# Rotation of the PSUM accumulation banks, PE waits before reusing a bank, and order of weight splits and accumulator reads per slot

A Trainium2 kernel in raw Bass, reviewed for correctness before it was run.

## The reference

~~~python
import jax, jax.numpy as jnp
from jax import lax
import numpy as np
D_MODEL = 1024
BATCH = 1
SEQ = 2048
DEPTH = 1
MIX_WIDTH = D_MODEL
WIDTH_A = MIX_WIDTH // 2
WIDTH_B = MIX_WIDTH - WIDTH_A
HEADS_A = 4
HEAD_DIM_A = WIDTH_A // HEADS_A
GROUPS_B = 4
CHUNK = 128
CONV_K = 3
PLE_DIM = 256
EPS = 1e-6
SPLITS = [WIDTH_A, WIDTH_A, WIDTH_A, WIDTH_B, WIDTH_B, WIDTH_B, WIDTH_B]
PROJ_WIDTH = sum(SPLITS)
kernel_name = "hybrid_sgu_shortconv_ple_trunk"
def rmsnorm(x, g):
    xf = x.astype(jnp.float32)
    y = xf * lax.rsqrt(jnp.mean(xf * xf, axis=-1, keepdims=True) + EPS)
    return (y * g.astype(jnp.float32)).astype(x.dtype)
def layernorm(x, g, b):
    xf = x.astype(jnp.float32)
    mu = jnp.mean(xf, axis=-1, keepdims=True)
    xc = xf - mu
    var = jnp.mean(xc * xc, axis=-1, keepdims=True)
    y = xc * lax.rsqrt(var + EPS)
    return (y * g.astype(jnp.float32) + b.astype(jnp.float32)).astype(x.dtype)
def spatial_gating(u, v, ln_g, ln_b, w_s, b_s):
    bsz, s_len, _ = v.shape
    n_chunks = s_len // CHUNK
    v = layernorm(v, ln_g, ln_b)
    vh = v.reshape(bsz, n_chunks, CHUNK, HEADS_A, HEAD_DIM_A)
    mask = jnp.tril(jnp.ones((CHUNK, CHUNK), dtype=w_s.dtype))
    ws = w_s * mask[None]
    mixed = jnp.einsum('hts,bnshd->bnthd', ws, vh)
    mixed = mixed + jnp.transpose(b_s)[None, None, :, :, None]
    return u * mixed.reshape(bsz, s_len, WIDTH_A)
def gated_short_conv(h, gate_b, gate_c, conv_w):
    s_len = h.shape[1]
    xc = gate_c * h
    xp = jnp.pad(xc, ((0, 0), (CONV_K - 1, 0), (0, 0)))
    y = xp[:, 0:s_len] * conv_w[:, 0]
    for k in range(1, CONV_K):
        y = y + xp[:, k:k + s_len] * conv_w[:, k]
    return gate_b * y
def setup_inputs(seed: int = 0) -> dict:
    key = jax.random.key(seed)
    ks = jax.random.split(key, 16)
    f32 = jnp.float32
    x = jax.random.normal(ks[0], (BATCH, SEQ, D_MODEL), f32)
    p = jax.random.normal(ks[1], (DEPTH, BATCH, SEQ, PLE_DIM), f32)
    norm_g = 1.0 + 0.02 * jax.random.normal(ks[2], (DEPTH, D_MODEL), f32)
    w_in = jax.random.normal(ks[3], (DEPTH, D_MODEL, PROJ_WIDTH), f32) * D_MODEL ** -0.5
    ln_v_g = 1.0 + 0.02 * jax.random.normal(ks[4], (DEPTH, WIDTH_A), f32)
    ln_v_b = 0.02 * jax.random.normal(ks[5], (DEPTH, WIDTH_A), f32)
    w_s = 0.5 * jax.random.normal(ks[6], (DEPTH, HEADS_A, CHUNK, CHUNK), f32) * CHUNK ** -0.5
    b_s = 1.0 + 0.1 * jax.random.normal(ks[7], (DEPTH, HEADS_A, CHUNK), f32)
    conv_w = jax.random.normal(ks[8], (DEPTH, WIDTH_B, CONV_K), f32) * CONV_K ** -0.5
    w_out = jax.random.normal(ks[9], (DEPTH, MIX_WIDTH, D_MODEL), f32) * MIX_WIDTH ** -0.5
    ple_norm_g = 1.0 + 0.02 * jax.random.normal(ks[10], (DEPTH, D_MODEL), f32)
    w_ple_gate = jax.random.normal(ks[11], (DEPTH, D_MODEL, D_MODEL), f32) * D_MODEL ** -0.5
    w_ple_proj = 0.5 * jax.random.normal(ks[12], (DEPTH, PLE_DIM, D_MODEL), f32) * PLE_DIM ** -0.5
    final_g = 1.0 + 0.02 * jax.random.normal(ks[13], (D_MODEL,), f32)
    return {"x": x, "p": p, "norm_g": norm_g, "w_in": w_in, "ln_v_g": ln_v_g,
            "ln_v_b": ln_v_b, "w_s": w_s, "b_s": b_s, "conv_w": conv_w,
            "w_out": w_out, "ple_norm_g": ple_norm_g, "w_ple_gate": w_ple_gate,
            "w_ple_proj": w_ple_proj, "final_g": final_g}
def reference(x, p, norm_g, w_in, ln_v_g, ln_v_b, w_s, b_s, conv_w, w_out,
              ple_norm_g, w_ple_gate, w_ple_proj, final_g):
    split_idx = list(np.cumsum(SPLITS)[:-1])
    for i in range(DEPTH):
        hn = rmsnorm(x, norm_g[i])
        proj = hn @ w_in[i]
        u_a, v_a, z_a, h_b, gb, gc, z_b = jnp.split(proj, split_idx, axis=-1)
        out_a = spatial_gating(u_a, v_a, ln_v_g[i], ln_v_b[i], w_s[i], b_s[i]) * jax.nn.silu(z_a)
        out_b = gated_short_conv(h_b, gb, gc, conv_w[i]) * jax.nn.silu(z_b)
        x = x + jnp.concatenate([out_a, out_b], axis=-1) @ w_out[i]
        gate = jax.nn.sigmoid(rmsnorm(x, ple_norm_g[i]) @ w_ple_gate[i])
        x = x + gate * (p[i] @ w_ple_proj[i])
    return rmsnorm(x, final_g)
_drawn_inputs = setup_inputs
def setup_inputs(seed=0):
    import zlib
    import numpy as np
    out = dict(_drawn_inputs(seed))
    spreads = {}
    factors = {'norm_g': 3.172,
     'ln_v_g': 64.0,
     'ln_v_b': 64.0,
     'ple_norm_g': 64.0,
     'final_g': 7.519,
     'p': 7.726,
     'b_s': 5.361,
     'w_ple_gate': 8.0,
     'w_ple_proj': 7.731}
    for name, (base, spread) in spreads.items():
        noise = np.random.default_rng([zlib.crc32(name.encode()), seed]).standard_normal(out[name].shape)
        drawn = base * np.exp(spread * noise) if base else spread * noise
        out[name] = __import__('jax').numpy.asarray(drawn.astype(out[name].dtype))
    for name, factor in factors.items():
        out[name] = (out[name] * factor).astype(out[name].dtype)
    return out
~~~

## The kernel before

This version passed the check below.

Parts that the change does not touch are left out, as marked.

~~~python
from contextlib import ExitStack
import concourse.bass as bass
from concourse import mybir
P = 128
HALF = 512
F32 = mybir.dt.float32
F32R = mybir.dt.float32r
I32 = mybir.dt.int32
BF16 = mybir.dt.bfloat16
ALU = mybir.AluOpType
ACT = mybir.ActivationFunctionType
EPS = 1e-6
RSQRT_MAGIC = 0x5F3759DF
NEWTON_ROUNDS = 3
V0, T0, O0, G0, UNITS = 0, 4, 28, 36, 46
Q = 4 * UNITS
PARTS = ("z_a", "u", "h", "gate_c", "gate_b", "z_b")
O_CHUNKS = ((4, 5), (6, 7), (0, 1), (2, 3))
def unit_kind(u):
    if u < T0:
        return "V", 0, u
    if u < O0:
        return "T", (u - T0) // 6, (u - T0) % 6
    if u < G0:
        return "O", (u - O0) // 4, (u - O0) % 4
    half, part = divmod(u - G0, 5)
    return ("P", half, 0) if part == 0 else ("G", half, part - 1)
READERS = (["act"] * 4 + ["dve", "dve", "act", "dve", "dve", "dve"] * 4 + ["dve"] * 8 + ["act"] * 16)
ACC_BANKS = 6
ACT_READS = READERS.count("act")
DVE_READS = READERS.count("dve")
def acc_index(u, tile):
    kind, a, part = unit_kind(u)
    if kind == "V":
        return tile
    if kind == "T":
        return u
    if kind == "O":
        return 28 + 4 * a + tile
    return 36 + 8 * a + (4 if kind == "G" else 0) + tile
def reads_through(n):
    return READERS[:n + 1].count(READERS[n])
JOBS_AFTER = {
    27: [("mix", 0, 0), ("mix", 1, 0)],
    28: [("mix", 2, 0), ("mix", 3, 0)],
    29: [("xt", 0, 0), ("xt", 0, 1)],
    30: [("pt", 0, 0), ("pt", 1, 0)],
    31: [("xt", 1, 0), ("xt", 1, 1)],
    32: [("x1t", 0, 0), ("x1t", 1, 0)],
    33: [("x1t", 2, 0), ("x1t", 3, 0)],
    36: [("x1t", 0, 1), ("x1t", 1, 1)],
    37: [("x1t", 2, 1), ("x1t", 3, 1)],
# ... lines 53 to 55 left out
JOBS = sum(len(v) for v in JOBS_AFTER.values())
PRO_JOBS = 10
def jobs_of(last):
    return [(u, job) for u in sorted(JOBS_AFTER) for job in JOBS_AFTER[u] if not (last and job[0] == "xt")]
def build(nc, x, p, norm_g, w_in, ln_v_g, ln_v_b, w_s, b_s, conv_w, w_out, ple_norm_g, w_ple_gate,
          w_ple_proj, final_g, out):
# ... lines 62 to 65 left out
    KC = d // P
    TILES = HALF // P
    BLOCKS = seq // HALF
    KP = ple // P
# ... lines 70 to 80 left out
    with ExitStack() as ctx:
        def sb(name, shape, dt):
            return ctx.enter_context(nc.sbuf_tensor(name, shape, dt))
        def sem(name):
            return ctx.enter_context(nc.semaphore(name))
# ... lines 86 to 128 left out
        acc = ctx.enter_context(nc.psum_tensor("acc", [P, ACC_BANKS, HALF], F32))
        small = ctx.enter_context(nc.psum_tensor("small", [P, 2, HALF], F32))
# ... lines 131 to 166 left out
        VEC_PRO, VEC_BLOCK = 23, 92
        EVENTS_PRO, EVENTS = 2, 5
# ... lines 169 to 186 left out
        def quarter(b, u, tile=3):
            return b * Q + 4 * u + tile + 1
        def event(b, e):
            return b * EVENTS + EVENTS_PRO + e + 1
        def over_blocks(eng, body):
# ... lines 192 to 195 left out
        def _(sp):
            def load_w(b, u):
                if not (isinstance(b, int) and b == 0 and u < 2):
                    sp.wait_ge(w_lo_ready, b * UNITS + u - 1)
                sp.dma_start(w_view(w_raw, u), w_source(u)).then_inc(w_landed[u % 2], 16)
            sp.sem_inc(out_stored, 16 * TILES)
# ... lines 202 to 207 left out
            sp.dma_start(uz[:, 0, :].rearrange("t (h s) -> t h s", h=heads),
                         w_s[0].rearrange("h t s -> t h s")).then_inc(const_landed, 16)
            sp.dma_start(uz[:, 1, :], b_s.rearrange("l h t -> l (h t)").to_broadcast([P, heads * P])).then_inc(const_landed, 16)
            load_w(0, 2)
            with nc.allow_non_contiguous_dma(reason="a few hundred parameters, once"):
# ... lines 213 to 218 left out
            for u in range(4, 8):
                load_w(0, u)
            def body(b, last):
                for u in range(8, UNITS if last else UNITS + 8):
                    load_w(b, u)
# ... lines 224 to 232 left out
                    if u in (31, 33) and not last:
                        i = 2 if u == 31 else 3
                        sp.wait_ge(xt_done, b * 8 + 8 + 2 * (i - 1))
                        sp.dma_start(x_in[:, i % 2, :], x_tiles[b + 1, i]).then_inc(x_in_landed[i % 2], 16)
# ... lines 237 to 242 left out
        def _(pool):
# ... lines 244 to 253 left out
            pool.wait_ge(const_landed, 16 * 7)
            wsn = uz[:, 0, :].rearrange("t (h s) -> t h s", h=heads)
            pool.affine_select(out=wsn, in_=wsn, compare_op=ALU.is_ge, fill=0.0, base=0,
                               pattern=[[0, heads], [-1, P]], channel_multiplier=1).then_inc(masked, 1)
        @block.tensor
        def _(pe):
            def product(ps, left_hi, left_lo, right_hi, right_lo, first, last):
                pe.matmul(ps, left_hi, right_hi, start=first, stop=False)
                pe.matmul(ps, left_hi, right_lo, start=False, stop=False)
                return pe.matmul(ps, left_lo, right_hi, start=False, stop=last)
            def wait_bank(b, n):
                if n >= ACC_BANKS:
                    m = n - ACC_BANKS
                    if READERS[m] == "act":
                        pe.wait_ge(acc_read_act, b * ACT_READS + ACT_READS + reads_through(m))
                    else:
                        pe.wait_ge(acc_read_dve, b * DVE_READS + reads_through(m))
                else:
                    m = max(i for i in range(len(READERS)) if i % ACC_BANKS == n)
                    pe.wait_ge(acc_read_act, b * ACT_READS + reads_through(m))
            def unit(b, u, tiles=range(TILES)):
                kind, a, part = unit_kind(u)
                pe.wait_ge(w_lo_ready, b * UNITS + u + 1)
                hi, lo = w_view(w_hi, u), w_view(w_lo, u)
                if kind == "T":
                    n = acc_index(u, 0)
                    wait_bank(b, n)
                    for k in range(KC):
                        ins = product(acc[:, n % ACC_BANKS, :], hi[:, k, :], lo[:, k, :],
                                      hn_hi[:, k, :], hn_lo[:, k, :], k == 0, k == KC - 1)
                        if k % 2:
                            ins.then_inc(quarters, 1)
                    return
                left_hi, left_lo, k0, first, last = {
                    "V": (hn_hi, hn_lo, 2 * part, part == 0, part == 3),
                    "O": (mix_hi, mix_lo, O_CHUNKS[part][0], part == 0, part == 3),
                    "P": (pt_hi, pt_lo, 0, True, True),
                    "G": (x1_hi, x1_lo, 2 * part, part == 0, part == 3),
                }[kind]
                for i in tiles:
                    n = acc_index(u, i)
                    if first:
                        wait_bank(b, n)
                    for kk in range(2):
                        k, t = k0 + kk, slice(i * P, (i + 1) * P)
                        ins = product(acc[:, n % ACC_BANKS, :], left_hi[:, k, t], left_lo[:, k, t],
                                      hi[:, kk, :], lo[:, kk, :], first and kk == 0, last and kk == 1)
                    ins.then_inc(quarters, 1)
            def transposes(bank, sources, done):
                for n, s in enumerate(sources):
                    ins = pe.transpose(small[:, bank, n * P:(n + 1) * P], s, ident[:, :])
                ins.then_inc(done, 1)
            def first_xt(i):
                pe.wait_ge(xn_ready, i + 1)
                for half in range(2):
                    if i:
                        pe.wait_ge(small_read, 2 * i + half - 1)
                    transposes(half, [x_res[:, i, (4 * half + k) * P:(4 * half + k + 1) * P] for k in range(4)], xt_done)
            def first_v(i):
                pe.wait_ge(small_read, 2 * i + 2)
                unit(0, 0, (i,))
            pe.wait_ge(ident_ready, 1)
            first_xt(0)
            first_xt(1)
# ... lines 318 to 322 left out
            first_v(3)
            pe.wait_ge(masked, 1)
            transposes(0, [uz[:, 0, h * P:(h + 1) * P] for h in range(heads)], wst_done)
            pe.wait_ge(small_read, 9)
            pe.matmul(small[:, 1, :], ones_r[:, :], wst_hi[:, :, :], start=True, stop=False)
            pe.matmul(small[:, 1, :], ones_r[:, :], wst_lo[:, :, :], start=False, stop=True).then_inc(wst_done, 1)
            def body(b, last):
                index = {job: n for n, (_, job) in enumerate(jobs_of(last))}
                def small_count(job):
                    return b * JOBS + PRO_JOBS + index[job] + 1
                for u in range(1, UNITS if last else UNITS + 1):
                    if u == UNITS:
                        pe.wait_ge(small_read, b * JOBS + PRO_JOBS + JOBS)
                        unit(b + 1, 0)
                        continue
                    kind, a, part = unit_kind(u)
                    if kind == "O" and a == 0:
                        pe.wait_ge(branch_lo_ready, b * 8 + 2 * (part + 1))
                    if kind == "P" and a == 0:
                        pe.wait_ge(small_read, small_count(("pt", 1, 0)))
                    if kind == "G" and a == 0 and part in (0, 2):
                        pe.wait_ge(small_read, small_count(("x1t", 3, part // 2)))
                    unit(b, u)
                    for job in JOBS_AFTER.get(u, ()):
                        if job not in index:
                            continue
                        what, i, half = job
                        n = index[job]
                        pe.wait_ge(small_read, b * JOBS + PRO_JOBS + n - 1)
                        if what == "mix":
                            pe.wait_ge(v_lo_ready, b * TILES + TILES)
                            for c in range(TILES):
                                hs = slice(i * P, (i + 1) * P)
                                ins = product(small[:, n % 2, c * P:(c + 1) * P], x1_hi[:, c, hs], x1_lo[:, c, hs],
                                              wst_hi[:, i, :], wst_lo[:, i, :], True, True)
                            ins.then_inc(mix_done, 1)
                        elif what == "xt":
                            pe.wait_ge(xn_ready, b * TILES + TILES + i + 1)
                            xt_bank = n % 2
                            transposes(xt_bank, [x_in[:, i % 2, (4 * half + k) * P:(4 * half + k + 1) * P]
                                                 for k in range(4)], xt_done)
                        elif what == "pt":
                            pe.wait_ge(p_landed, b * 16 + 16)
                            transposes(n % 2, [p_nat[:, t, i * P:(i + 1) * P] for t in range(TILES)], pt_done)
                        else:
                            pe.wait_ge(acc_read_dve, b * DVE_READS + reads_through(28 + 4 * half + i))
                            transposes(n % 2, [x_res[:, i, (4 * half + k) * P:(4 * half + k + 1) * P]
                                               for k in range(4)], x1t_done)
            over_blocks(pe, body)
        @block.scalar
        def _(act):
            act.sem_inc(acc_read_act, ACT_READS)
            def sigmoid_table():
                act.activation(warm[:, 1:2], warm[:, 0:1], ACT.Sigmoid)
            def split_hi(b, u):
                act.wait_ge(w_landed[u % 2], (b * (UNITS // 2) + u // 2 + 1) * 16)
                if not (isinstance(b, int) and b == 0 and u < 2):
                    act.wait_ge(quarters, b * Q + 4 * (u - 1))
                if unit_kind(u % UNITS)[0] == "G":
                    k = 2 * unit_kind(u)[2]
                    for kk in range(2):
                        ins = act.activation(w_view(w_hi, u)[:, kk, :], w_view(w_raw, u)[:, kk, :], ACT.Copy,
                                             scale=ple_c[:, k + kk:k + kk + 1])
                else:
                    ins = act.activation(w_hi[:, u % 2, :], w_raw[:, u % 2, :], ACT.Copy)
                ins.then_inc(w_hi_ready, 1)
            def squares(source, col, done):
                if done is not None:
                    act.wait_ge(squares_done, done)
                act.activation(square[:, :], source, ACT.Square, accum_out=sums[:, col:col + 1]).then_inc(squares_done, 1)
            def small_hi(bank, target):
                k = target.shape[1]
                act.activation(target, small[:, bank, :].rearrange("p (k n) -> p k n", k=k),
                               ACT.Copy).then_inc(small_hi_ready, 1)
            def hn_part(t, i, half):
                return t[:, 4 * half:4 * half + 4, i * P:(i + 1) * P]
            act.wait_ge(pool_set, 1)
            sigmoid_table()
            for i in range(TILES):
                act.wait_ge(x_first_landed[i], 16)
                squares(x_res[:, i, :], C_X + i, i or None)
                if i % 2:
                    split_hi(0, i // 2)
            for i in range(TILES):
                for half in range(2):
                    act.wait_ge(xt_done, 2 * i + half + 1)
                    small_hi(half, hn_part(hn_hi, i, half))
            act.wait_ge(wst_done, 1)
            small_hi(0, wst_hi[:, :, :])
            for u in range(2, 5):
                split_hi(0, u)
            PRO_HI, HI_JOBS = 9, JOBS - heads
            def body(b, last):
                jobs = jobs_of(last)
                sigmoid_table()
                for slot in range(4, 50):
                    if not last or slot + 1 < UNITS:
                        split_hi(b, slot + 1)
                    kind, a, part = unit_kind(slot - 1) if slot <= UNITS else ("end", 0, 0)
                    if slot == 4:
                        for i in range(TILES):
                            act.wait_ge(quarters, quarter(b, 3, i))
                            act.activation(v_raw[:, i, :], acc[:, acc_index(3, i) % ACC_BANKS, :], ACT.Copy).then_inc(acc_read_act, 1)
                    if kind == "T":
                        bank = acc[:, acc_index(slot - 1, 0) % ACC_BANKS, :]
                        what = PARTS[part]
                        if what in ("z_a", "z_b"):
                            g = 0 if what == "z_a" else 1
                            act.wait_ge(quarters, quarter(b, slot - 1))
                            if a:
                                if g == 0:
                                    act.wait_ge(acc_read_dve, b * DVE_READS + 5 * (a - 1) + 2)
                                else:
                                    act.wait_ge(branch_ready, b * 8 + a)
                            act.activation(gate[:, g, :], bank, ACT.Sigmoid).then_inc(sigmoid_ready, 1)
                        if what == "u":
                            act.wait_ge(v_norm_ready, b * TILES + a + 1)
                            act.activation(x1_hi[:, a, :], v_raw[:, a, :], ACT.Copy).then_inc(v_hi_ready, 1)
                        if what == "h":
                            act.wait_ge(quarters, quarter(b, slot - 1))
                            if a:
                                act.wait_ge(acc_read_dve, b * DVE_READS + 5 * (a - 1) + 3)
                            act.activation(h_copy[:, :], bank, ACT.Copy).then_inc(acc_read_act, 1)
                        if what == "z_b":
                            act.wait_ge(branch_ready, b * 8 + a + 1)
                            act.activation(mix_hi[:, 4 + a, :], branch[:, a % 2, :], ACT.Copy).then_inc(branch_hi_ready, 1)
                    if kind == "P":
                        for i in range(TILES):
                            act.wait_ge(quarters, quarter(b, slot - 1, i))
                            act.activation((uz, v_raw)[a][:, i, :], acc[:, acc_index(slot - 1, i) % ACC_BANKS, :],
                                           ACT.Copy).then_inc(acc_read_act, 1)
                    if kind == "G" and part == 3:
                        if a == 0:
                            act.wait_ge(rstd_ready, event(b, 1 if last else 2))
                        for i in range(TILES):
                            act.wait_ge(quarters, quarter(b, slot - 1, i))
                            if 4 * a + i >= 2:
                                act.wait_ge(x2_ready, b * 8 + 4 * a + i - 1)
                            act.activation(gate[:, i % 2, :], acc[:, acc_index(slot - 1, i) % ACC_BANKS, :],
                                           ACT.Sigmoid, scale=rstd[:, C_X1 + i:C_X1 + i + 1]).then_inc(acc_read_act, 1)
                    for n, (u, (what, i, half)) in enumerate(jobs):
                        if u != slot - 1:
                            continue
                        if what == "mix":
                            act.wait_ge(branch_ready, b * 8 + 4 + i + 1)
                            act.activation(mix_hi[:, i, :], branch[:, i % 2, :], ACT.Copy).then_inc(branch_hi_ready, 1)
                        elif what == "xt":
                            act.wait_ge(xt_done, b * 8 + 8 + 2 * i + half + 1)
                            small_hi(n % 2, hn_part(hn_hi, i, half))
                        elif what == "pt":
                            act.wait_ge(pt_done, b * KP + i + 1)
                            small_hi(n % 2, pt_hi[:, i:i + 1, :])
                        else:
                            act.wait_ge(x1t_done, b * 8 + 4 * half + i + 1)
                            small_hi(n % 2, hn_part(x1_hi, i, half))
                    if slot == 10 and not last:
                        for i in (0, 1):
                            act.wait_ge(x_in_landed[i], (b * 2 + 1) * 16)
                            squares(x_in[:, i, :], C_X + i, b * 12 + 4 + i)
                    if slot == 34 and not last:
                        for i in (2, 3):
                            act.wait_ge(x_in_landed[i % 2], (b * 2 + 2) * 16)
                            squares(x_in[:, i % 2, :], C_X + i, b * 12 + 4 + i)
                    if slot == 37:
                        for i in range(TILES):
                            act.wait_ge(acc_read_dve, b * DVE_READS + 25 + i)
                            squares(x_res[:, i, :], C_X1 + i, b * 12 + 4 + (0 if last else 4) + i)
                    if slot == 47:
                        for i in range(TILES):
                            act.wait_ge(x2_ready, b * 8 + 4 + i + 1)
                            squares(x_res[:, i, :], C_X2 + i, b * 12 + 4 + (4 if last else 8) + i)
            over_blocks(act, body)
        @block.vector
        def _(dve):
            steps = [0]
            def mark(ins):
                steps[0] += 1
                ins.then_inc(vec_step, 1)
            def step(b, ins):
                mark(ins)
                wait_steps(b)
            def wait_steps(b):
                if b is None:
                    dve.wait_ge(vec_step, steps[0])
                else:
                    dve.wait_ge(vec_step, b * VEC_BLOCK + VEC_PRO + steps[0])
            def split_lo(b, u):
                dve.wait_ge(w_hi_ready, b * UNITS + u + 1)
                if unit_kind(u % UNITS)[0] == "G":
                    k = 2 * unit_kind(u)[2]
# ... lines 513 to 517 left out
                else:
                    ins = dve.tensor_tensor(w_lo[:, u % 2, :], w_raw[:, u % 2, :],
                                            w_hi[:, u % 2, :].bitcast(F32), ALU.subtract)
                ins.then_inc(w_lo_ready, 1)
            def small_lo(bank, hi, lo):
                k = lo.shape[1]
                dve.tensor_tensor(lo, small[:, bank, :].rearrange("p (k n) -> p k n", k=k),
                                  hi.bitcast(F32), ALU.subtract).then_inc(small_read, 1)
            def hn_part(t, i, half):
                return t[:, 4 * half:4 * half + 4, i * P:(i + 1) * P]
            def mean_squares(b, c0, c1):
                step(b, dve.tensor_scalar(var[:, c0:c1], sums[:, c0:c1], 1.0 / d, EPS, ALU.mult, ALU.add))
            def rsqrt(b, c0, c1):
# ... lines 531 to 534 left out
                for r in range(NEWTON_ROUNDS):
# ... lines 536 to 538 left out
                    if r < NEWTON_ROUNDS - 1:
                        step(b, ins)
                ins.then_inc(rstd_ready, 1)
            def normalise_x(tile, i):
                dve.scalar_tensor_tensor(out=tile, in0=tile, scalar=rstd[:, C_X + i:C_X + i + 1], in1=norm_b[:, :],
# ... lines 544 to 549 left out
            for pair in range(2):
# ... lines 551 to 554 left out
                if pair == 0:
                    dve.wait_ge(norm_landed, 16)
                dve.wait_ge(rstd_ready, pair + 1)
                normalise_x(x_res[:, 2 * pair, :], 2 * pair)
                normalise_x(x_res[:, 2 * pair + 1, :], 2 * pair + 1)
                first_lo(2 * pair)
                if pair:
                    first_lo(3)
                else:
                    first_lo(1)
            dve.wait_ge(w_lo_ready, 2)
            dve.wait_ge(small_hi_ready, 9)
            small_lo(0, wst_hi[:, :, :], wst_lo[:, :, :])
            for u in range(2, 5):
                split_lo(0, u)
                if u == 2:
                    dve.wait_ge(wst_done, 2)
                    dve.wait_ge(const_landed, 16 * 7)
                    for h in range(heads):
                        ins = dve.scalar_tensor_tensor(
                            out=mix_add[:, h, :], in0=small[:, 1, h * P:(h + 1) * P], scalar=ln_b_c[:, h:h + 1],
                            in1=uz[:, 1, h * P:(h + 1) * P], op0=ALU.mult, op1=ALU.add)
                    ins.then_inc(small_read, 1)
            assert steps[0] == VEC_PRO
            PRO_HI, HI_JOBS = 9, JOBS - heads
            def body(b, last):
                steps[0] = 0
                jobs = jobs_of(last)
                for slot in range(4, 50):
                    if not last or slot + 1 < UNITS:
                        split_lo(b, slot + 1)
                    kind, a, part = unit_kind(slot - 1) if slot <= UNITS else ("end", 0, 0)
                    if slot == 4:
                        for i in range(TILES):
                            dve.wait_ge(acc_read_act, b * ACT_READS + ACT_READS + i + 1)
                            if i:
                                wait_steps(b)
                            mark(dve.bn_stats(bn[:, i, :], v_raw[:, i, :]))
                            if i:
                                mark(dve.bn_aggr(mean_var[:, i - 1, :], bn[:, i - 1, :]))
                        wait_steps(b)
                        mark(dve.tensor_scalar(var[:, C_V:C_V + 3], mean_var[:, 0:3, 1], EPS, None, ALU.add))
                        mark(dve.bn_aggr(mean_var[:, 3, :], bn[:, 3, :]))
                        wait_steps(b)
                        step(b, dve.tensor_scalar(var[:, C_V + 3:C_V + 4], mean_var[:, 3:4, 1], EPS, None, ALU.add))
                        rsqrt(b, C_V, C_V + 4)
                    if kind == "T":
                        bank = acc[:, acc_index(slot - 1, 0) % ACC_BANKS, :]
                        reads = b * DVE_READS + 5 * a
                        what = PARTS[part]
                        dve.wait_ge(quarters, quarter(b, slot - 1)) if what != "h" else None
                        if what == "z_a":
                            dve.wait_ge(sigmoid_ready, b * 8 + 2 * a + 1)
                            dve.tensor_tensor(gate[:, 0, :], bank, gate[:, 0, :], ALU.mult).then_inc(acc_read_dve, 1)
                        if what == "u":
                            dve.wait_ge(acc_read_dve, reads + 1)
                            dve.tensor_tensor(uz[:, a, :], bank, gate[:, 0, :], ALU.mult).then_inc(acc_read_dve, 1)
                            if a == 0:
                                dve.wait_ge(rstd_ready, event(b, 0))
                            dve.tensor_scalar(v_raw[:, a, :], v_raw[:, a, :], mean_var[:, a, 0:1],
                                              rstd[:, C_V + a:C_V + a + 1], ALU.subtract, ALU.mult).then_inc(v_norm_ready, 1)
                            dve.wait_ge(v_norm_ready, b * TILES + a + 1)
                            dve.wait_ge(v_hi_ready, b * TILES + a + 1)
                            dve.tensor_tensor(x1_lo[:, a, :], v_raw[:, a, :], x1_hi[:, a, :].bitcast(F32),
                                              ALU.subtract).then_inc(v_lo_ready, 1)
                        if what == "gate_c":
                            step(b, dve.tensor_copy(xc[:, 0:2], xc_tail[:, a, :]))
                            dve.wait_ge(acc_read_act, b * ACT_READS + ACT_READS + 4 + a + 1)
                            dve.tensor_tensor(xc[:, 2:], bank, h_copy[:, :], ALU.mult).then_inc(acc_read_dve, 1)
                            dve.wait_ge(acc_read_dve, reads + 3)
                            step(b, dve.tensor_scalar(conv[:, :], xc[:, 0:HALF], conv_c[:, a, 0:1], None, ALU.mult))
                            for k in (1, 2):
                                step(b, dve.scalar_tensor_tensor(out=conv[:, :], in0=xc[:, k:k + HALF],
                                                                 scalar=conv_c[:, a, k:k + 1], in1=conv[:, :],
                                                                 op0=ALU.mult, op1=ALU.add))
                            step(b, dve.tensor_copy(xc_tail[:, a, :], xc[:, HALF:HALF + 2]))
                        if what == "gate_b":
                            dve.tensor_tensor(conv[:, :], bank, conv[:, :], ALU.mult).then_inc(acc_read_dve, 1)
                        if what == "z_b":
                            dve.wait_ge(sigmoid_ready, b * 8 + 2 * a + 2)
                            dve.tensor_tensor(gate[:, 1, :], bank, gate[:, 1, :], ALU.mult).then_inc(acc_read_dve, 1)
                            dve.wait_ge(acc_read_dve, reads + 5)
                            dve.tensor_tensor(branch[:, a % 2, :], gate[:, 1, :], conv[:, :], ALU.mult).then_inc(branch_ready, 1)
                            dve.wait_ge(branch_ready, b * 8 + a + 1)
                            dve.wait_ge(branch_hi_ready, b * 8 + a + 1)
                            dve.tensor_tensor(mix_lo[:, 4 + a, :], branch[:, a % 2, :], mix_hi[:, 4 + a, :].bitcast(F32),
                                              ALU.subtract).then_inc(branch_lo_ready, 1)
                    if kind == "O" and part == 3:
                        if a == 0:
                            dve.wait_ge(x_res_landed, b * 16 + 16)
                        for i in range(TILES):
                            dve.wait_ge(quarters, quarter(b, slot - 1, i))
                            xh = x_res[:, i, a * HALF:(a + 1) * HALF]
                            dve.tensor_tensor(xh, acc[:, acc_index(slot - 1, i) % ACC_BANKS, :], xh, ALU.add).then_inc(acc_read_dve, 1)
                    if kind == "G" and part == 3:
                        for i in range(TILES):
                            dve.wait_ge(acc_read_act, b * ACT_READS + ACT_READS + 12 + 8 * a + i + 1)
                            pp = (uz, v_raw)[a][:, i, :]
                            step(b, dve.tensor_tensor(pp, gate[:, i % 2, :], pp, ALU.mult))
                            xh = x_res[:, i, a * HALF:(a + 1) * HALF]
                            dve.tensor_tensor(xh, pp, xh, ALU.add).then_inc(x2_ready, 1)
                    hi_jobs = 0
                    for n, (u, (what, i, half)) in enumerate(jobs):
                        if u == slot - 1:
                            if what == "mix":
                                br = branch[:, i % 2, :]
                                dve.wait_ge(mix_done, b * heads + i + 1)
                                dve.scalar_tensor_tensor(
                                    out=br.rearrange("p (c t) -> p c t", c=TILES),
                                    in0=small[:, n % 2, :].rearrange("p (c t) -> p c t", c=TILES),
                                    scalar=ln_g_c[:, i:i + 1],
                                    in1=mix_add[:, i:i + 1, :].to_broadcast([P, TILES, P]),
                                    op0=ALU.mult, op1=ALU.add).then_inc(small_read, 1)
                                dve.wait_ge(small_read, b * JOBS + PRO_JOBS + n + 1)
                                dve.tensor_tensor(br, br, uz[:, i, :], ALU.mult).then_inc(branch_ready, 1)
                                dve.wait_ge(branch_ready, b * 8 + 4 + i + 1)
                                dve.wait_ge(branch_hi_ready, b * 8 + 4 + i + 1)
                                dve.tensor_tensor(mix_lo[:, i, :], br, mix_hi[:, i, :].bitcast(F32),
                                                  ALU.subtract).then_inc(branch_lo_ready, 1)
                            else:
                                dve.wait_ge(small_hi_ready, b * HI_JOBS + PRO_HI + hi_jobs + 1)
                                if what == "pt":
                                    small_lo(n % 2, pt_hi[:, i:i + 1, :], pt_lo[:, i:i + 1, :])
                                else:
                                    th, tl = (hn_hi, hn_lo) if what == "xt" else (x1_hi, x1_lo)
                                    small_lo(n % 2, hn_part(th, i, half), hn_part(tl, i, half))
                        if what != "mix":
                            hi_jobs += 1
                    if not last:
                        if slot in (11, 39):
                            c0 = C_X if slot == 11 else C_X + 2
                            dve.wait_ge(squares_done, b * 12 + 4 + (2 if slot == 11 else 4))
                            mean_squares(b, c0, c0 + 2)
                            rsqrt(b, c0, c0 + 2)
                        for i in {17: (0,), 23: (1,), 40: (2, 3)}.get(slot, ()):
                            if i in (0, 2):
                                dve.wait_ge(rstd_ready, event(b, 1 + i))
                            normalise_x(x_in[:, i % 2, :], i)
                    if slot == 38:
                        dve.wait_ge(squares_done, b * 12 + 4 + (4 if last else 8))
                        mean_squares(b, C_X1, C_X1 + 4)
                        rsqrt(b, C_X1, C_X1 + 4)
                    if slot == 47:
                        dve.wait_ge(squares_done, b * 12 + 4 + (8 if last else 12))
                        mean_squares(b, C_X2, C_X2 + 4)
                        rsqrt(b, C_X2, C_X2 + 4)
                    if slot == 49:
                        dve.wait_ge(rstd_ready, event(b, 2 if last else 4))
                        for i in range(TILES):
                            dve.scalar_tensor_tensor(out=x_res[:, i, :], in0=x_res[:, i, :],
                                                     scalar=rstd[:, C_X2 + i:C_X2 + i + 1], in1=final_b[:, :],
                                                     op0=ALU.mult, op1=ALU.mult).then_inc(y_ready, 1)
                if not last:
                    assert steps[0] == VEC_BLOCK, steps[0]
            over_blocks(dve, body)
_INS = ["x", "p", "norm_g", "w_in", "ln_v_g", "ln_v_b", "w_s", "b_s", "conv_w", "w_out", "ple_norm_g",
        "w_ple_gate", "w_ple_proj", "final_g"]
def kernel(**inputs):
# ... lines 713 to 718 left out
    for name in _INS:
        a = _np.ascontiguousarray(inputs[name])
        arrays[f"in_{name}_dram"] = a
        args.append(nc.dram_tensor(f"in_{name}_dram", a.shape, _mybir.dt.from_np(a.dtype), kind="ExternalInput").ap())
    out = nc.dram_tensor("out_dram", inputs["x"].shape, _mybir.dt.float32, kind="ExternalOutput").ap()
# ... lines 724 to 727 left out
~~~

## The change

The change shifts the accumulator rotation with `bank_of`, so that each block's last products and the next block's first ones meet in fewer banks. PE drops its bank wait when the weight-split semaphore for the unit already covers the earlier read. In the slots named by `READ_FIRST`, ACT and DVE read the accumulators before splitting the next weights, so PE gets its banks back sooner. The rstd for the second pair of next-block x tiles moves from slot 39 to slot 35, and their normalisation is spread over slots 39 and 40.

~~~diff
--- before.py
+++ after.py
@@ -37,10 +37,15 @@
         return u
     if kind == "O":
         return 28 + 4 * a + tile
     return 36 + 8 * a + (4 if kind == "G" else 0) + tile
+def bank_of(n):
+    return (n if n < 8 else n + 2) % ACC_BANKS
+def unit_of(n):
+    return max(u for u in range(UNITS) if n in (acc_index(u, 0), acc_index(u, 3)) or acc_index(u, 0) < n < acc_index(u, 3))
 def reads_through(n):
     return READERS[:n + 1].count(READERS[n])
+READ_FIRST = (32, 36, 46)
 JOBS_AFTER = {
     27: [("mix", 0, 0), ("mix", 1, 0)],
     28: [("mix", 2, 0), ("mix", 3, 0)],
     29: [("xt", 0, 0), ("xt", 0, 1)],
@@ -260,27 +265,31 @@
             def product(ps, left_hi, left_lo, right_hi, right_lo, first, last):
                 pe.matmul(ps, left_hi, right_hi, start=first, stop=False)
                 pe.matmul(ps, left_hi, right_lo, start=False, stop=False)
                 return pe.matmul(ps, left_lo, right_hi, start=False, stop=last)
-            def wait_bank(b, n):
-                if n >= ACC_BANKS:
-                    m = n - ACC_BANKS
+            def wait_bank(b, u, n):
+                before = [m for m in range(n) if bank_of(m) == bank_of(n)]
+                if before:
+                    m = before[-1]
+                    if unit_of(m) <= u - 2:
+                        return
                     if READERS[m] == "act":
-                        pe.wait_ge(acc_read_act, b * ACT_READS + ACT_READS + reads_through(m))
+                        pe.wait_ge(acc_read_act, b * ACT_READS + reads_through(m))
                     else:
                         pe.wait_ge(acc_read_dve, b * DVE_READS + reads_through(m))
-                else:
-                    m = max(i for i in range(len(READERS)) if i % ACC_BANKS == n)
-                    pe.wait_ge(acc_read_act, b * ACT_READS + reads_through(m))
+                    return
+                m = max(m for m in range(len(READERS)) if bank_of(m) == bank_of(n))
+                if unit_of(m) > UNITS + u - 2 and not (isinstance(b, int) and b == 0):
+                    pe.wait_ge(acc_read_act, b * ACT_READS + reads_through(m) - ACT_READS)
             def unit(b, u, tiles=range(TILES)):
                 kind, a, part = unit_kind(u)
                 pe.wait_ge(w_lo_ready, b * UNITS + u + 1)
                 hi, lo = w_view(w_hi, u), w_view(w_lo, u)
                 if kind == "T":
                     n = acc_index(u, 0)
-                    wait_bank(b, n)
+                    wait_bank(b, u, n)
                     for k in range(KC):
-                        ins = product(acc[:, n % ACC_BANKS, :], hi[:, k, :], lo[:, k, :],
+                        ins = product(acc[:, bank_of(n), :], hi[:, k, :], lo[:, k, :],
                                       hn_hi[:, k, :], hn_lo[:, k, :], k == 0, k == KC - 1)
                         if k % 2:
                             ins.then_inc(quarters, 1)
                     return
@@ -292,12 +301,12 @@
                 }[kind]
                 for i in tiles:
                     n = acc_index(u, i)
                     if first:
-                        wait_bank(b, n)
+                        wait_bank(b, u, n)
                     for kk in range(2):
                         k, t = k0 + kk, slice(i * P, (i + 1) * P)
-                        ins = product(acc[:, n % ACC_BANKS, :], left_hi[:, k, t], left_lo[:, k, t],
+                        ins = product(acc[:, bank_of(n), :], left_hi[:, k, t], left_lo[:, k, t],
                                       hi[:, kk, :], lo[:, kk, :], first and kk == 0, last and kk == 1)
                     ins.then_inc(quarters, 1)
             def transposes(bank, sources, done):
                 for n, s in enumerate(sources):
@@ -370,9 +379,8 @@
                                                for k in range(4)], x1t_done)
             over_blocks(pe, body)
         @block.scalar
         def _(act):
-            act.sem_inc(acc_read_act, ACT_READS)
             def sigmoid_table():
                 act.activation(warm[:, 1:2], warm[:, 0:1], ACT.Sigmoid)
             def split_hi(b, u):
                 act.wait_ge(w_landed[u % 2], (b * (UNITS // 2) + u // 2 + 1) * 16)
@@ -415,17 +423,17 @@
             def body(b, last):
                 jobs = jobs_of(last)
                 sigmoid_table()
                 for slot in range(4, 50):
-                    if not last or slot + 1 < UNITS:
+                    if slot not in READ_FIRST and (not last or slot + 1 < UNITS):
                         split_hi(b, slot + 1)
                     kind, a, part = unit_kind(slot - 1) if slot <= UNITS else ("end", 0, 0)
                     if slot == 4:
                         for i in range(TILES):
                             act.wait_ge(quarters, quarter(b, 3, i))
-                            act.activation(v_raw[:, i, :], acc[:, acc_index(3, i) % ACC_BANKS, :], ACT.Copy).then_inc(acc_read_act, 1)
+                            act.activation(v_raw[:, i, :], acc[:, bank_of(acc_index(3, i)), :], ACT.Copy).then_inc(acc_read_act, 1)
                     if kind == "T":
-                        bank = acc[:, acc_index(slot - 1, 0) % ACC_BANKS, :]
+                        bank = acc[:, bank_of(acc_index(slot - 1, 0)), :]
                         what = PARTS[part]
                         if what in ("z_a", "z_b"):
                             g = 0 if what == "z_a" else 1
                             act.wait_ge(quarters, quarter(b, slot - 1))
@@ -448,19 +456,21 @@
                             act.activation(mix_hi[:, 4 + a, :], branch[:, a % 2, :], ACT.Copy).then_inc(branch_hi_ready, 1)
                     if kind == "P":
                         for i in range(TILES):
                             act.wait_ge(quarters, quarter(b, slot - 1, i))
-                            act.activation((uz, v_raw)[a][:, i, :], acc[:, acc_index(slot - 1, i) % ACC_BANKS, :],
+                            act.activation((uz, v_raw)[a][:, i, :], acc[:, bank_of(acc_index(slot - 1, i)), :],
                                            ACT.Copy).then_inc(acc_read_act, 1)
                     if kind == "G" and part == 3:
                         if a == 0:
-                            act.wait_ge(rstd_ready, event(b, 1 if last else 2))
+                            act.wait_ge(rstd_ready, event(b, 1 if last else 3))
                         for i in range(TILES):
                             act.wait_ge(quarters, quarter(b, slot - 1, i))
                             if 4 * a + i >= 2:
                                 act.wait_ge(x2_ready, b * 8 + 4 * a + i - 1)
-                            act.activation(gate[:, i % 2, :], acc[:, acc_index(slot - 1, i) % ACC_BANKS, :],
+                            act.activation(gate[:, i % 2, :], acc[:, bank_of(acc_index(slot - 1, i)), :],
                                            ACT.Sigmoid, scale=rstd[:, C_X1 + i:C_X1 + i + 1]).then_inc(acc_read_act, 1)
+                    if slot in READ_FIRST and (not last or slot + 1 < UNITS):
+                        split_hi(b, slot + 1)
                     for n, (u, (what, i, half)) in enumerate(jobs):
                         if u != slot - 1:
                             continue
                         if what == "mix":
@@ -580,14 +590,14 @@
             def body(b, last):
                 steps[0] = 0
                 jobs = jobs_of(last)
                 for slot in range(4, 50):
-                    if not last or slot + 1 < UNITS:
+                    if slot not in READ_FIRST and (not last or slot + 1 < UNITS):
                         split_lo(b, slot + 1)
                     kind, a, part = unit_kind(slot - 1) if slot <= UNITS else ("end", 0, 0)
                     if slot == 4:
                         for i in range(TILES):
-                            dve.wait_ge(acc_read_act, b * ACT_READS + ACT_READS + i + 1)
+                            dve.wait_ge(acc_read_act, b * ACT_READS + i + 1)
                             if i:
                                 wait_steps(b)
                             mark(dve.bn_stats(bn[:, i, :], v_raw[:, i, :]))
                             if i:
@@ -598,9 +608,9 @@
                         wait_steps(b)
                         step(b, dve.tensor_scalar(var[:, C_V + 3:C_V + 4], mean_var[:, 3:4, 1], EPS, None, ALU.add))
                         rsqrt(b, C_V, C_V + 4)
                     if kind == "T":
-                        bank = acc[:, acc_index(slot - 1, 0) % ACC_BANKS, :]
+                        bank = acc[:, bank_of(acc_index(slot - 1, 0)), :]
                         reads = b * DVE_READS + 5 * a
                         what = PARTS[part]
                         dve.wait_ge(quarters, quarter(b, slot - 1)) if what != "h" else None
                         if what == "z_a":
@@ -618,9 +628,9 @@
                             dve.tensor_tensor(x1_lo[:, a, :], v_raw[:, a, :], x1_hi[:, a, :].bitcast(F32),
                                               ALU.subtract).then_inc(v_lo_ready, 1)
                         if what == "gate_c":
                             step(b, dve.tensor_copy(xc[:, 0:2], xc_tail[:, a, :]))
-                            dve.wait_ge(acc_read_act, b * ACT_READS + ACT_READS + 4 + a + 1)
+                            dve.wait_ge(acc_read_act, b * ACT_READS + 4 + a + 1)
                             dve.tensor_tensor(xc[:, 2:], bank, h_copy[:, :], ALU.mult).then_inc(acc_read_dve, 1)
                             dve.wait_ge(acc_read_dve, reads + 3)
                             step(b, dve.tensor_scalar(conv[:, :], xc[:, 0:HALF], conv_c[:, a, 0:1], None, ALU.mult))
                             for k in (1, 2):
@@ -644,16 +654,18 @@
                             dve.wait_ge(x_res_landed, b * 16 + 16)
                         for i in range(TILES):
                             dve.wait_ge(quarters, quarter(b, slot - 1, i))
                             xh = x_res[:, i, a * HALF:(a + 1) * HALF]
-                            dve.tensor_tensor(xh, acc[:, acc_index(slot - 1, i) % ACC_BANKS, :], xh, ALU.add).then_inc(acc_read_dve, 1)
+                            dve.tensor_tensor(xh, acc[:, bank_of(acc_index(slot - 1, i)), :], xh, ALU.add).then_inc(acc_read_dve, 1)
                     if kind == "G" and part == 3:
                         for i in range(TILES):
-                            dve.wait_ge(acc_read_act, b * ACT_READS + ACT_READS + 12 + 8 * a + i + 1)
+                            dve.wait_ge(acc_read_act, b * ACT_READS + 12 + 8 * a + i + 1)
                             pp = (uz, v_raw)[a][:, i, :]
                             step(b, dve.tensor_tensor(pp, gate[:, i % 2, :], pp, ALU.mult))
                             xh = x_res[:, i, a * HALF:(a + 1) * HALF]
                             dve.tensor_tensor(xh, pp, xh, ALU.add).then_inc(x2_ready, 1)
+                    if slot in READ_FIRST and (not last or slot + 1 < UNITS):
+                        split_lo(b, slot + 1)
                     hi_jobs = 0
                     for n, (u, (what, i, half)) in enumerate(jobs):
                         if u == slot - 1:
                             if what == "mix":
@@ -680,16 +692,16 @@
                                     small_lo(n % 2, hn_part(th, i, half), hn_part(tl, i, half))
                         if what != "mix":
                             hi_jobs += 1
                     if not last:
-                        if slot in (11, 39):
+                        if slot in (11, 35):
                             c0 = C_X if slot == 11 else C_X + 2
                             dve.wait_ge(squares_done, b * 12 + 4 + (2 if slot == 11 else 4))
                             mean_squares(b, c0, c0 + 2)
                             rsqrt(b, c0, c0 + 2)
-                        for i in {17: (0,), 23: (1,), 40: (2, 3)}.get(slot, ()):
+                        for i in {17: (0,), 23: (1,), 39: (2,), 40: (3,)}.get(slot, ()):
                             if i in (0, 2):
-                                dve.wait_ge(rstd_ready, event(b, 1 + i))
+                                dve.wait_ge(rstd_ready, event(b, 1 + i // 2))
                             normalise_x(x_in[:, i % 2, :], i)
                     if slot == 38:
                         dve.wait_ge(squares_done, b * 12 + 4 + (4 if last else 8))
                         mean_squares(b, C_X1, C_X1 + 4)
~~~

## The check

The check is the build for the chip, then a run in the instruction-level simulator with its race detector on. The run must end, and the outputs must be finite and agree with the reference within bounds. The ways it can end:

A. it passes
B. a data race: two accesses to the same memory (SBUF, PSUM or DRAM) that nothing orders, a PSUM bank conflict among them
C. a semaphore race: a wait that different increments can meet, or an increment or clear that is not ordered with a wait and can change what the wait sees
D. deadlock or hang: instructions wait on each other for ever, whether the build finds the cycle, the simulator stops, or the run times out
E. NaN or inf turns up in an output or on the way
F. wrong values: finite, but they differ from the reference by more than the check allows
G. a read of memory that was never written or still holds another tile's data, or an access out of bounds
H. the build refuses the kernel: no space, an operand or instruction that the hardware rules do not allow, or a check of the builder such as low-precision accumulation
I. the chip stops the program with an error

## The review, before the run

**Riskiest: the skipped bank waits.** `wait_bank` returns with no wait when `unit_of(m) <= u - 2`. What remains is `pe.wait_ge(w_lo_ready, b * UNITS + u + 1)`. Split u is issued in slot u-1, and reads of unit u-2 are issued in that same slot. In an ordinary slot the split comes first, so `w_lo_ready` covers reads only through unit u-3. It covers u-2 only if slot u-1 is in `READ_FIRST = (32, 36, 46)`.

Every unit that opens an accumulation group:
- u=4, 5: m=50, 51 (unit 45 of the previous block, read in slot 46). Their splits are in slots 49 and 4. Safe.
- u=6, 7: m=0, 1 (unit 3, read in slot 4), splits in slots 5 and 6. Safe.
- u=8..27: m lies at least four units back. Safe.
- u=28: m=22..25, newest read in slot 26, split in slot 27. Safe.
- u=32: m=26, 27 skip safely. m=28, 29 (unit 31) wait on `acc_read_dve` 21 and 22.
- u=36: m=30, 31 were read in slot 32. m=32, 33 are waited for.
- u=37: m=34, 35 belong to unit 35 = u-2. Slot 36 is in `READ_FIRST`, so DVE reads them before `split_lo(37)`. Safe. m=36, 37 are waited for.
- u=41: m=38, 39 are old. m=40, 41 wait for `acc_read_act` 13 and 14.
- u=42: n=48, 49 use banks 2 and 3, with m=42, 43. `unit_of(42)` is 40 = u-2, so both waits are dropped, yet slot 41 is not in `READ_FIRST`.
- Next block u=0: banks 0 and 1 were read in slot 42. Banks 2 and 3 wait for 21 and 22. Safe.

**Working out u=42.** In slot 41 ACT runs `split_hi(b, 42)` first. It then runs the four Sigmoid reads of n=40..43, which raise `acc_read_act` to 13..16. DVE's `split_lo(42)` needs only `w_hi_ready`, so it can precede all four reads.

PE's newest `acc_read_act` wait is 14, from unit 41 tile 3. That proves n=40 and n=41 were read, not n=42 and n=43. ACT's read of n=42 also waits for `x2_ready` from DVE, which delays it further. PE may therefore start `product(acc[:, 2, :], ...)` while ACT still reads bank 2, and the same holds for bank 3.

In non-final blocks the elided `xt` jobs might order this through `small_read`. The final block drops them (`not (last and job[0] == "xt")`), so PE has no further wait there. This is a WAR hazard and a same-bank PE/ACT access. The Trainium skill's PSUM page says such a pair needs a semaphore, because hardware does not arbitrate. Timing may separate the two accesses, but no happens-before edge does.

**Counts.** The initial `sem_inc(acc_read_act, ACT_READS)` is gone, and every visible `+ ACT_READS` went with it. Per block there are 24 ACT reads: V 1–4, h 5–8, P 9–12, G 13–16, P 17–20, G 21–24. The DVE waits `i + 1`, `4 + a + 1` and `12 + 8 * a + i + 1` agree. Cross-block u=0 subtracts 24 from (b+1)*24. Right.

**Rstd events.** The order is now V 0, slot 11 is 1, slot 35 is 2, slot 38 is 3, slot 47 is 4. ACT's `event(b, 1 if last else 3)` and DVE's `event(b, 1 + i // 2)` match. Squares from slot 34 give count 4 before the slot 35 wait. The step total stays 92.

**Deadlock.** Slot 32 now waits for `x_res_landed` before `split_lo(33)`. The SP line that loads `x_res` is not shown. It is a problem only if issued at or after `load_w(35)`, which is unlikely. In slot 46 the reads need unit 45, which does not depend on split 47.

**Other.** Shapes, dtypes and start flags are unchanged. Accumulating groups hold their banks through all four parts. Nothing new is read unwritten.

**Least trust:** the `u - 2` skip in `wait_bank` at u=42, set against a `READ_FIRST` without 41.

Chances: A 5%, B 87%, C 2%, D 3%, E 0.5%, F 1%, G 0.5%, H 0.5%, I 0.5%.

Forecast: B

## The result

The version failed with a data race.

~~~text
PsumBankConflict: PSUM bank conflict (core 0): Activation READ(acc) and the earlier PE WRITE(acc) both use PSUM bank 2, partitions 0-31, and nothing orders them: the earlier instruction is PE instruction #1164 and engine Activation is only synchronized with PE instructions through #1126. Two engines may not access one 2048-byte PSUM bank within the same 32-partition quadrant at the same time, reads included and whether or not their bytes overlap (here partitions 0-127 on PE and 0-127 on Activation): the bank is one single-ported RAM per partition and the hardware does not arbitrate. On trn2 the NEFF runs to completion and NRT reports TRAINIUM_NC_ERROR_TYPE_PSUM_COLLISION (NRT_EXEC_COMPLETED_WITH_ERR, code 1004), a colliding read can return corrupted data and a colliding Activation or DVE write is mostly dropped; measured for every pairing of a PE write, an Activation read or write and a DVE read or write in one block, clean across quadrants and across banks. Order the two with a semaphore wait, or put them on different banks. (neuron-cc's scheduler fences such pairs, in a pass concourse does not run; Tile serializes the accesses to each PSUM bank.)
Prior Instruction I-1924 :  PE Matmult out=[dt.float32@acc_set+1024:[[3072, 128], [1, 512]]] in=[dt.float32r@w_hi_set+512:[[2048, 128], [1, 512]], dt.float32r@x1_lo_set+512:[[4096, 128], [1, 128]]] start_tensor_calc=False stop_tensor_calc=False tile_size=(128, 128) tile_position=(0, 0)  update:S[quarters]++1
Current Instruction I-3921 : ACT Activation wait:S[x2_ready]>=R[Activation_tmp_3485] out=[dt.float32@gate_set:[[1024, 128], [1, 512]]] in=[dt.float32@acc_set+1024:[[3072, 128], [1, 512]], 0, dt.float32@rstd_set+10:[[16, 128], [1, 1]], 0] func=ActivationFunctionType.Sigmoid  update:S[acc_read_act]++1
~~~

## The repair

A later version passed the same check. Against the failing version:

~~~diff
--- before.py
+++ after.py
@@ -264,27 +264,27 @@
         def _(pe):
             def product(ps, left_hi, left_lo, right_hi, right_lo, first, last):
                 pe.matmul(ps, left_hi, right_hi, start=first, stop=False)
                 pe.matmul(ps, left_hi, right_lo, start=False, stop=False)
                 return pe.matmul(ps, left_lo, right_hi, start=False, stop=last)
             def wait_bank(b, u, n):
                 before = [m for m in range(n) if bank_of(m) == bank_of(n)]
                 if before:
                     m = before[-1]
-                    if unit_of(m) <= u - 2:
+                    if unit_of(m) <= u - 3:
                         return
                     if READERS[m] == "act":
                         pe.wait_ge(acc_read_act, b * ACT_READS + reads_through(m))
                     else:
                         pe.wait_ge(acc_read_dve, b * DVE_READS + reads_through(m))
                     return
                 m = max(m for m in range(len(READERS)) if bank_of(m) == bank_of(n))
-                if unit_of(m) > UNITS + u - 2 and not (isinstance(b, int) and b == 0):
+                if unit_of(m) > UNITS + u - 3 and not (isinstance(b, int) and b == 0):
                     pe.wait_ge(acc_read_act, b * ACT_READS + reads_through(m) - ACT_READS)
             def unit(b, u, tiles=range(TILES)):
                 kind, a, part = unit_kind(u)
                 pe.wait_ge(w_lo_ready, b * UNITS + u + 1)
                 hi, lo = w_view(w_hi, u), w_view(w_lo, u)
                 if kind == "T":
                     n = acc_index(u, 0)
                     wait_bank(b, u, n)
                     for k in range(KC):
~~~

## Which parts matter

Each of these was run through the same check:

- only the part of the repair at lines 273 to 273 (from `if unit_of(m) <= u - 2:`) of the failing version: passed the check
- only the part of the repair at lines 281 to 281 (from `if unit_of(m) > UNITS + u - 2 and not (isinstance(b, int) and b == 0):`) of the failing version: failed with a data race, as before

## Why

**The fault.** `wait_bank` drops the wait for an earlier read when `if unit_of(m) <= u - 2:` holds. That leaves `pe.wait_ge(w_lo_ready, b * UNITS + u + 1)` as the only wait in `unit` that could order it. The weight split for unit u is issued in slot u-1, and so are the accumulator reads of unit u-2. The split covers those reads only if slot u-1 is in `READ_FIRST = (32, 36, 46)`. Slot 41 is not.

At u=42, tile 0 is n=48 and `bank_of(48)` is 50 % 6 = 2. The previous user of bank 2 is m=42, whose `unit_of` is 40, equal to u-2. The wait is skipped. Tile 1 does the same with n=49 and m=43 in bank 3. In slot 41 ACT and DVE issue split 42 first, and only then does ACT read n=40 to 43. PE's newest wait on `acc_read_act` is 14, from unit 41 tile 3, which covers n=40 and n=41 only.

**Matching the message.** The PE instruction reads `x1_lo_set+512`, that is k=1 and tile 0. It reads `w_hi_set+512`, the even weight buffer with kk=1, and writes bank 2. That is the sixth matmul of unit 42.

The ACT instruction reads bank 2 into `gate` at offset 0 and waits on `x2_ready`. Two reads fit that: n=42 in slot 41, and n=48 in slot 46. The second first waits for `quarters` of unit 45, which would place ACT beyond #1164. So the read is n=42, with i=2.

ACT's knowledge through #1126 fits `split_hi(b, 42)`, which waits until unit 40 is complete. Counting only matmuls and transposes from the start, with the partly left-out prologue taken as one `first_xt` and one `first_v` per tile, unit 40 of the first block ends at 1126. The distance to #1164 is 38: 24 matmuls of unit 41, 6 of unit 42, and 8 left over. Eight is two jobs of four transposes, which fits `xt` jobs for tile 2 in the left-out lines. That points to a non-final block, since the last block has no `xt` jobs. Those jobs would be n=18 and 19, and their `small_read` waits reach jobs 16 and 17, served in slot 38. They order nothing about slot 41, and neither does their `xn_ready` wait, since tile 2 is normalised in slot 39.

The report calls the PE write the earlier one. In that order ACT would read unit 42's first partial product where the finished n=42 should be, because the first matmul has `start=True`.

**The repair.** With `u - 3` at line 273, 40 <= 39 is false. PE then waits for `acc_read_act` 15 before n=48 and 16 before n=49, counted from the block's start. These are exactly the missing edges, so this is a cure. Line 273 alone passed.

The same line also adds waits at u=37, for m=34 and 35 (`acc_read_dve` 27 and 28). Slot 36 is in `READ_FIRST`, so DVE had already read those before `split_lo(b, 37)`. These waits are redundant.

Line 281 alone failed as before. It changes no outcome. For u=0 the last users belong to units 41, 41, 45 and 45, tested against 44 or 43. For u=4 and 5 unit 45 is tested against 48 and 49, or 47 and 48. Every comparison gives the same answer.

**Not settled.** The block is inferred from instruction counts. The last block has the same gap by the code, but no report shows it. Whether 41 in `READ_FIRST` would also cure the fault was not run.

## On a chip

Yes, it could do harm on a chip. The Trainium skill's PSUM page says hardware does not arbitrate such a pair: a TensorE write against a ScalarE read of one bank and quadrant raises a collision error, and the read mostly gets wrong data. Even without an exact overlap, the code lets unit 42's starting matmul overwrite n=42 before ACT has read it; how often timing would bring this about on a chip is not shown.

## The review in hindsight

The review found the fault and chose the right letter. The deciding step was to list every unit that opens an accumulation group and set `unit_of(m) <= u - 2` against the slot order. That left u=42 as the only case with a reader in unit u-2 and no entry in `READ_FIRST`. It then counted PE's newest `acc_read_act` wait as 14, where 15 and 16 were needed.

One point was left open that printed lines could narrow. It said "In non-final blocks the elided `xt` jobs might order this through `small_read`" and leaned on the final block. The 18 printed jobs number 0 to 17, so the next two wait on `small_read` only through jobs 16 and 17, which are served in slot 38. The first two `xt` jobs after them cannot order slot 41, and the instruction counts in the report fit a non-final block.

## What to carry to other kernels

When a wait is dropped because another semaphore is said to cover it, check the order of issue inside the slot that raises that semaphore. A split issued before the reads in the same slot does not cover them. Evaluate the skip condition for every unit that reuses a bank, and look hardest at the cases of equality. A list of exceptions such as `READ_FIRST` must hold every slot on which the condition relies; where it does not, the condition has to be stricter, here by one unit.
